# A change to a kernel

A Trainium2 kernel in raw Bass. Each change is traced through the code before it is run; then its result is given, and at the end why.

## The inputs

From the reference program:

~~~python
D_MODEL = 1024
BATCH = 1
SEQ = 256
DEPTH = 1
HEAD_DIM = 64
POOL_WIDTH = D_MODEL // 4
POOL_WINDOWS = (2, 4, 8, 16)
POOL_GROUPS = len(POOL_WINDOWS)
POOL_GROUP_DIM = POOL_WIDTH // POOL_GROUPS
ATTN_WIDTH = D_MODEL - POOL_WIDTH
ATTN_HEADS = ATTN_WIDTH // HEAD_DIM
DILATION_CFG = ((128, 1), (512, 4), (2048, 16))
N_DIL = len(DILATION_CFG)
HEADS_PER_DIL = ATTN_HEADS // N_DIL
ATTN_OUT_WIDTH = HEADS_PER_DIL * HEAD_DIM
IN_PROJ_WIDTH = POOL_WIDTH + 3 * ATTN_WIDTH
OUT_PROJ_WIDTH = POOL_WIDTH + ATTN_OUT_WIDTH
ROT_DIM = HEAD_DIM // 4
ROPE_THETA = 500000.0
D_FF = 11 * D_MODEL // 4
CONV_WIDTH = 3
BLOCK = 128
NORM_EPS = 1e-6
N_MOD = 6
DEPTH_2 = 2
ROPE_THETA_2 = 10000.0
Q_BLOCK = 128
A_HEADS = 8
A_HEAD_DIM = 64
IDX_HEADS = 8
IDX_DIM = 64
DSA_TOPK_MAX = 256
B_HEADS = 8
B_HEAD_DIM = 64
MOBA_BLOCK = 256
MOBA_TOPK = 3
MOBA_Q_CHUNK = 16
EVEN_IN_COLS = int(sum(EVEN_COLS))
EVEN_SPLITS = tuple(int(c) for c in np.cumsum(EVEN_COLS)[:-1])
C_HEADS = 16
def setup_inputs(seed=0):
    out = dict(first_inputs(seed))
    for name, value in second_inputs(seed + 1).items():
        if name != "x":
            out[name + "_2"] = value
    return out
def setup_inputs(seed=0):
    import zlib
    import numpy as np
    out = dict(_drawn_inputs(seed))
    spreads = {}
    factors = {'b_pool': 3.189,
     'conv_b': 4.742,
     'attn_norm_2': 3.709,
     'ffn_norm_2': 8.0,
     'final_norm_2': 2.838,
     'mla_q_norm_2': 8.0,
     'mla_kv_norm_2': 8.0,
     'peer_w_q_2': 3.669,
     'peer_sub_keys_2': 3.68,
     'peer_u_2': 4.106,
     'peer_v_2': 3.675}
    for name, (base, spread) in spreads.items():
        noise = np.random.default_rng([zlib.crc32(name.encode()), seed]).standard_normal(out[name].shape)
        drawn = base * np.exp(spread * noise) if base else spread * noise
        out[name] = __import__('jax').numpy.asarray(drawn.astype(out[name].dtype))
    for name, factor in factors.items():
        out[name] = (out[name] * factor).astype(out[name].dtype)
    return out
~~~

## The kernel

This version passes the check below. Parts that the changes do not touch are left out, as marked.

~~~python
import numpy as np
import concourse.bass as bass
from concourse import mybir
from contextlib import ExitStack
F32 = mybir.dt.float32
U32 = mybir.dt.uint32
I32 = mybir.dt.int32
ALU = mybir.AluOpType
ACT = mybir.ActivationFunctionType
AX = mybir.AxisListType
D = 1024
NEG = -1.0e30
LOW = -3.0e38
EPS = 1e-6
D_FF = 2816
NG = 16
NW = 6
NB = 6
PACE = (296.0, 216.3, 243.3)
C_ID, C_MASK, C_FREQ, C_SGN, C_IOTA, C_END = 0, 128, 1152, 1264, 1376, 1392
PROJ = {
    "win": (D, [(512 * i, 512) for i in range(5)]),
    "hyi": (D, [(0, 512), (512, 128), (640, 512), (1152, 72), (1224, 512), (1736, 512), (2248, 512)]),
    "hyo": (D, [(0, 512), (512, 512)]),
    "mli": (D, [(0, 512), (512, 512), (1024, 32)]),
    "muq": (768, [(512 * i, 512) for i in range(3)]),
    "mkv": (256, [(512 * i, 512) for i in range(4)]),
# ... lines 28 to 33 stand in the diff
def by_vector(l, t, hd, j):
    return j % 2 == 1 and (hd < 4 and not ((l, t) == (0, 0) and hd < 2) or (l, t) == (1, 1))
ROUNDS = [(l, tile, hd) for l in range(2) for tile in range(2) for hd in range(8)]
def order():
    steps = []
    def put(*step):
        steps.append(step)
    def ada():
        for i in range(12):
            put("ada", i, 0)
            yield
            put("ada", i, 1)
            if i not in (0, 4, 8, 10):
                put("total", i - 1)
            if i in (9, 11):
                yield
            if i in (3, 7, 9, 11):
                put("total", i)
                for n in range({3: 0, 7: 6, 9: 8, 11: 10}[i], i + 1):
                    put("finish", n)
            elif i in (5, 6):
                put("finish", i - 1)
            yield
    def projection(name, tiles):
        K, cols = PROJ[name[0]]
        for c in range(len(cols)):
            for k0 in range(0, K // 128, 4):
                for t in tiles:
                    put("mm", name, tiles, c, k0, t)
                    yield 0.85 * min(4, K // 128 - k0)
            for t in tiles:
                put("evac", name, c, t)
    def attention(name, units, cost):
        for u in range(units + 2):
            if u < units:
                put("score", name, u)
            if 1 <= u <= units:
# ... lines 71 to 76 left out
    mods = ada()
    for _ in range(8):
# ... lines 79 to 82 left out
    win = projection(("win",), (0, 1))
    next(win)
    put("mod", "x1")
    put("angles")
    for n, _ in enumerate(win, 1):
# ... lines 88 to 92 left out
    for n, _ in enumerate(attention(("a1",), 8, 1.0)):
# ... lines 94 to 98 left out
    put("wout")
# ... lines 100 to 103 left out
    put("up", 0, 0)
# ... lines 105 to 107 left out
    for ch in range(11):
        put("up", ch, 1)
        if 1 <= ch <= 5:
            next(mods)
        if ch == 5:
            put("gfold")
    put("warm")
    for c in range(2):
        for k in range(22):
            put("down", 0, c, k)
# ... lines 118 to 123 left out
    def down_later():
        for c, ks in ((1, range(8, 22)), (1, range(8)), (0, range(22))):
            for k in ks:
                put("down", 1, c, k)
                yield
    later = down_later()
    for _ in range(14):
        next(later)
    def hybrid(t):
# ... lines 133 to 141 left out
        yield from projection(("hyi", t), (t,))
# ... lines 143 to 148 left out
        yield from projection(("hyo", t), (t,))
    def mla(t):
# ... lines 151 to 158 left out
        yield from projection(("mli", t), (t,))
        put("sq", f"m{t}q")
        put("sq", f"m{t}kv")
        yield 1.0
        put("norm", f"m{t}q")
        put("norm", f"m{t}kv")
        put("lin", t)
        yield from projection(("muq", t), (t,))
        yield from projection(("mkv", t), (t,))
# ... lines 168 to 172 left out
        yield from projection(("mlo", t), (t,))
    def choose(t, l):
# ... lines 175 to 182 left out
        put("keys", t, l)
        def pick(g):
            for part, units in enumerate((3.0, 3.0, 2.5, 2.5, 2.5, 2.5, 0.5)):
                put("pick", t, l, g, part)
                yield units
        picking = iter(())
        for g in range(4):
            for k0 in (0, 4):
                put("mm", ("wq", t, l), (t,), g, k0, t)
                yield 3.4
                for _, units in zip(range(4), picking):
                    yield units
# ... lines 195 to 198 left out
        else:
            left.append(picking)
# ... lines 201 to 203 left out
    for now, past in zip(ROUNDS + [None], [None] + ROUNDS):
        if now == (1, 1, 1):
            waiting = waiting + [("hold",)]
        for j in range(16):
            if now:
                experts.append(waiting + [("u", *now, j)])
                waiting = []
            if past:
                experts.append(waiting + [("v", *past, j)])
# ... lines 213 to 215 left out
    at = [0]
    def upto(n):
        while at[0] < min(n, len(experts)):
            steps.extend(experts[at[0]])
            at[0] += 1
    def together(until, total, *slow):
        first, spent = at[0], 0.0
        for gen in slow:
            for units in gen:
                spent += units or 1.0
# ... lines 226 to 228 left out
    for _ in hy:
        if steps[-1][0] in ("score", "turn", "value"):
            for _ in zip(range(2), later):
# ... lines 232 to 259 left out
def program(nc, a, out):
    ctx = ExitStack()
    with ctx:
        def sb(name, cols, dt=F32):
            return ctx.enter_context(nc.sbuf_tensor(name, [128, cols], dt))
# ... lines 265 to 268 left out
        xs = sb("xs", 2 * D)
        hs = sb("hs", 2 * D)
        hTs = sb("hTs", 8 * 256)
        gains = sb("gains", 3 * D)
        tabs = sb("tabs", 4 * 112)
        small = sb("small", 512)
        wring = sb("wring", NW * 2048)
        gring = sb("gring", NG * D)
# ... lines 277 to 285 left out
        w_landed = [sem(f"w_landed{i}") for i in range(NW + len(HELD))]
# ... lines 287 to 292 left out
        w_read = sem("w_read")
        vec, ada_read, ms_done, h_ready, x_ready, roped, top_ready, angle, gains_free, ones_ready = (
            sem(n) for n in ("vec", "ada_read", "ms_done", "h_ready", "x_ready", "roped", "top_ready", "angle",
                             "gains_free", "ones_ready"))
        gate_in, chosen, dotted, weighted, y_added, row_added = (
            sem(n) for n in ("gate_in", "chosen", "dotted", "weighted", "y_added", "row_added"))
        sq_done, rt_done, exp_done, silu_exp, sin_done, ffn_act, gate_exp, act_done, diag_ready = (
            sem(n) for n in ("sq_done", "rt_done", "exp_done", "silu_exp", "sin_done", "ffn_act", "gate_exp",
                             "act_done", "diag_ready"))
        summed = sem("summed")
        held = sem("held")
        ident = consts[:, C_ID:C_ID + 128]
        def mask(g, t):
            return consts[:, C_MASK + 256 * g + 128 * (1 - t):C_MASK + 256 * g + 256]
        iota = consts[:, C_IOTA:C_IOTA + 16]
        freq = consts[:, C_FREQ:C_FREQ + 112]
        sgn = consts[:, C_SGN:C_SGN + 112]
        x = [xs[:, D * t:D * (t + 1)] for t in range(2)]
        h = [hs[:, D * t:D * (t + 1)] for t in range(2)]
        hT = hTs[:, :].rearrange("p (k s) -> p k s", k=8)
        late = [gains[:, D * i:D * (i + 1)] for i in range(3)]
        norm_cols = small[:, 368:392]
        cc = tabs[:, 0:224].rearrange("p (t c) -> p t c", t=2)
        ss = tabs[:, 224:448].rearrange("p (t c) -> p t c", t=2)
# ... lines 317 to 322 stand in the diff
        gain = late + [gring[:, 13 * D:14 * D]]
        cw = keep[:, 0:128]
        crow = keep[0:8, 128:256]
        cwT = keep[:, 256:344]
        cwT_and_norms = keep[:, 256:368]
        ones = keep[:, 384:512]
        cT8 = small[:, 0:8]
        cact = small[:, 12:20]
        mod = gring[:, 0:6 * D]
        sh_m, sc_m, gt_m, sh_f, sc_f, gt_f = (mod[:, D * i:D * (i + 1)] for i in range(6))
        poolB = gring[:, 6 * D:8 * D].rearrange("p (s g t) -> p s g t", s=2, g=4)
        bp = gring[:, 8 * D:8 * D + 512]
        wp = gring[0:64, 8 * D + 512:8 * D + 768].rearrange("p (g c) -> p g c", g=4)
        accs = [gring[:, 12 * D + 512 * i:12 * D + 512 * i + 512] for i in range(2)]
        proj = keep[:, 1024:6144].rearrange("p (t c) -> p t c", t=2)
        cat = hs[:, 0:1024].rearrange("p (t c) -> p t c", t=2)
        mixT = hs[0:64, 1024:2048].rearrange("p (g t) -> p g t", g=4)
        qkT = work[:, 3072:6144].rearrange("p (b s) -> p b s", b=12)
        angb = work[:, 0:1120].rearrange("p (b t c) -> p b t c", b=5, t=2)
        ybuf = work[:, 3072:5120].rearrange("p (t c) -> p t c", t=2)
        gT = keep[:, 512:512 + 22 * 256].rearrange("p (j s) -> p j s", j=22)
        conv = [work[:, 1024 + 512 * i:1024 + 512 * (i + 1)] for i in range(4)]
        pj = work[:, 3072:5632]
        kT6 = keep[:, 0:1536].rearrange("p (b s) -> p b s", b=6)
# ... lines 347 to 367 left out
        norm_n = {s[1]: n for s, n in counted(("xnorm", "norm")).items() if s[0] == "norm"}
        h_n = {s[1]: n for n, s in enumerate((s for s in steps if s[0] == "mod" or (
            s[0] == "norm" and (s[1][0] in "hcm" or s[1][:3] == "fin"))), 1)}
        x_n = {s[1]: n for s, n in counted(("add",)).items()}
        unit_n = {s[1:]: n for s, n in counted(("score",)).items()}
        chosen_n = {s[1:4]: n for s, n in counted(("pick",)).items() if s[4] == 6}
        chosen_n = {key: n // 7 for key, n in chosen_n.items()}
        gather_n = {s: n - 1 for s, n in counted(("u", "v")).items()}
        gathers = [s for s in steps if s[0] in "uv"]
        dot_n = {s[1:]: n for s, n in counted(("u",)).items()}
        sum_n = {s[1:]: n for n, s in enumerate((s for s in steps if s[0] == "v" and not by_vector(*s[1:])), 1)}
        add_n = {s[1:]: n for n, s in enumerate((s for s in steps if s[0] == "v" and by_vector(*s[1:])), 1)}
        first_sum, last_sum, last_add = set(), set(), {}
        for tile in ((0, 0), (0, 1), (1, 0), (1, 1)):
            sums = [key for key in sum_n if key[0:2] == tile]
            first_sum.add(sums[0])
            last_sum.add(sums[-1])
            last_add[tile] = ([sum_n[sums[-1]]], [n for key, n in add_n.items() if key[0:2] == tile])
        round_n = {r: n for n, r in enumerate(ROUNDS, 1)}
        last_of = [("v", l, t, 7, 15) for l, t in ((0, 0), (0, 1), (1, 0), (1, 1))]
        y_n = {(s[1], s[2]): n for n, s in enumerate(last_of, 1)}
        roped_n = {}
        for s in steps:
            if s[0] == "evac" and (s[1][0], s[2]) == ("win", 3) or s[0] == "mrope" or (
                    s[0] == "evac" and s[1][0] == "hyi" and s[2] < 6):
                roped_n[s] = len(roped_n) + 1
        loads = []
        for s in steps:
            if s[0] == "ada":
                loads.append((s, 1))
            elif s[0] == "mm" and s[5] == s[2][0]:
                loads.append((("mm", s[1], s[3], s[4]), 1))
            elif s[0] == "keys":
                loads.append((s, 1))
            elif s[0] == "wout":
                loads += [(("wout", c, 0), 1) for c in range(2)]
            elif s[0] == "up" and (s[1], s[2]) != (0, 1):
                loads += [(("up", s[1], g), 2) for g in range(2)]
            elif s[0] == "down" and s[1] == 0 and s[3] % 4 == 0:
                loads.append((("down", s[2], s[3]), 1))
        w_at, w_before, tally = {}, {}, [0] * NW
        for n, key in enumerate(HELD):
            w_at[key] = (NW + n, 16)
        ringed = [load for load in loads if load[0] not in HELD]
        for n, (key, parts) in enumerate(ringed):
            tally[n % NW] += 16 * parts
            w_at[key] = (n % NW, tally[n % NW])
            w_before[key] = ringed[n - NW][0] if n >= NW else None
        use = {}
        w_free = {s: (ada_read, 2 * s[1] + s[2] + 1) for s, _ in loads if s[0] == "ada"}
        def norm_small(name):
            m = 2 if name == "x" else 1
            n = 0 if name == "x" else norm_n[name]
            at = 32 + 16 * (n % 8)
            return [small[:, at + m * i:at + m * (i + 1)] for i in range(8)]
        def unit_small(name, u):
            at = 160 + 8 * (unit_n[(name, u)] % 16)
            return small[:, at:at + 8]
        def unit(name, u):
            if name[0] == "a1":
                t, hh = u // 4, u % 4
                segs = []
                for g in range(3):
                    hd = 4 * g + hh
                    r = 64 * (hd % 2)
                    segs.append((qkT[r:r + 64, hd // 2, 128 * t:128 * t + 128], qkT[r:r + 64, 6 + hd // 2, :],
# ... lines 434 to 436 left out
            if name[0] == "ml":
                ob = work[:, 3072:4096]
                return t, [(mqT[:, u, :], mkT[0:96, u, :], lambda kt: mv[:, kt, 64 * u:64 * u + 64],
                            mask(3, t))], float(np.float32(96 ** -0.5)), ob[:, 64 * u:64 * u + 64]
# ... lines 441 to 461 left out
        def tensor_engine(eng):
# ... lines 463 to 476 left out
            def ready(key):
                b, n, _ = use[key]
                pe.wait_ge(emptied[b], n)
            def turn(key, srcs, who=None):
                for i0 in range(0, len(srcs), 4):
                    b, ps = take((*key, i0), who)
                    grp = srcs[i0:i0 + 4]
                    c = grp[0].shape[1]
# ... lines 485 to 491 left out
            def columns():
                pe.wait_ge(l_cols, 80)
                b, ps = take("cols", "vec")
# ... lines 495 to 499 left out
            def hturn(name, *_):
# ... lines 501 to 504 left out
            def lhs_of(name, t):
                cols = slice(128 * t, 128 * t + 128) if name[0] == "win" else slice(0, 128)
                if name[0] == "mkv":
                    return lambda k: hT[:, 6 + k, cols]
                return lambda k: hT[:, k, cols]
            def lhs_ready(name, t):
                key = {"win": ("hT", f"x{t}"), "hyi": ("hT", f"h{t}"), "mli": ("hT", f"m{t}"), "hyo": ("obT", "hy", t),
                       "mlo": ("obT", "ml", t), "muq": ("lin", t), "mkv": ("lin", t)}.get(name[0])
                if name[0] == "wq":
# ... lines 514 to 516 left out
            def mm(name, tiles, c, k0, t):
                K, cols = PROJ[name[0]]
                kt, n = K // 128, cols[c][1]
                nk = min(4, kt - k0)
                if k0 == 0 and t == tiles[0]:
                    for tl in tiles:
                        take(("mm", name, c, tl), "act" if name[0] == "wq" else "vec" if name[0] in (
                            "hyo", "mlo") or name[0] == "hyi" and c < 6 else None)
                b, n_full, _ = use[("mm", name, c, t)]
                ps = PS[:, 512 * b:512 * b + n]
                key = ("mm", name, c, k0)
                s, landed = w_at[key]
                pe.wait_ge(w_landed[s], landed)
                lhs_ready(name, t)
                lhs = lhs_of(name, t)
                for k in range(k0, k0 + nk):
                    ins = pe.e.matmul(ps, lhs(k), slot[s][:, k - k0, 0:n], start=(k == 0), stop=(k == kt - 1))
                if k0 + nk == kt:
# ... lines 535 to 541 left out
            def pool():
                pe.wait_ge(l_pool, 64)
                for t in range(2):
                    ready(("mm", ("win",), 0, t))
# ... lines 546 to 551 left out
                for t in range(2):
                    pe.wait_ge(roped, roped_n[("evac", ("win",), 3, t)])
# ... lines 554 to 562 left out
                for t in range(2):
                    for i0 in (0, 4, 8):
                        ready(("qk", t, i0))
                    for c in (3, 4):
                        ready(("mm", ("win",), c, t))
            def score(name, u):
                t, segs, _, _ = unit(name, u)
                if u == 0 and name[0] == "ml":
# ... lines 571 to 573 left out
                    for c in range(4):
                        ready(("mm", ("mkv", t), c, t))
                nk = 128 * (t + 1)
                for g, (q, k, _, _) in enumerate(segs):
                    b, ps = take(("score", name, u, g), "vec")
                    pe.e.matmul(ps[:, 0:nk], q, k[:, 0:nk], start=True, stop=True).then_inc(full[b], 1)
# ... lines 580 to 583 left out
            def value(name, u):
                t, segs, _, _ = unit(name, u)
# ... lines 586 to 589 left out
                if name[0] == "hy" and u == 0:
                    ready(("mm", ("hyi", t), 6, t))
# ... lines 592 to 601 left out
            def apart(key, lhs, kt, groups, banks):
                for t in range(2):
                    for c in groups:
                        b, ps = take((*key, t, c))
                        for k in range(kt):
                            load = ("wout", c, 0)
                            s, landed = w_at[load]
                            pe.wait_ge(w_landed[s], landed)
                            ins = pe.e.matmul(ps, lhs(k, t), slot[s][:, k % 4, :], start=(k == 0), stop=(k == kt - 1))
                            w_free[load] = (full[b], use[(*key, t, c)][1])
                        ins.then_inc(full[b], 1)
            def wout():
# ... lines 614 to 616 left out
            def down(t, c, k):
                if (t, c, k) == (0, 0, 0):
                    for ch in range(11):
                        ready(("uv", ch))
                if t == 0 and k == 0:
                    take(("dn", c), ("vec", "act")[c])
                load = ("down", c, k - k % 4)
                s, landed = w_at[load]
                pe.wait_ge(w_landed[s], landed)
                first, last = (0, 21) if t == 0 or c == 0 else (8, 7)
                ps = ybank[c] if t else PS[:, 512 * use[("dn", c)][0]:512 * use[("dn", c)][0] + 512]
                ins = pe.e.matmul(ps, gT[:, k, 128 * t:128 * t + 128], slot[s][:, k % 4, :], start=(k == first),
# ... lines 629 to 633 left out
                elif t and load not in HELD and k in (11, 15, 19, 21):
# ... lines 635 to 637 left out
            def up(ch, half):
                if half or ch == 0:
                    if half == 0 or ch:
                        take(("ug", ch), "vec")
                        take(("uv", ch), "vec")
                c0, n = ((0, 128) if half == 0 else (128, 128)) if ch == 0 else (0, 256)
                if ch == 0:
                    for _, i0 in h_groups(f"f{half}"):
                        ready(("hT", f"f{half}", i0))
                for key, off in ((("ug", ch), 0), (("uv", ch), 256)):
                    b, n_full, _ = use[key]
                    for j in range(2):
                        for k in range(8):
                            s, landed = w_at[("up", ch, k // 4)]
                            pe.wait_ge(w_landed[s], landed)
                            ins = pe.e.matmul(PS[:, 512 * b + 256 * j + c0:512 * b + 256 * j + c0 + n],
                                              slot[s][:, k % 4, off + 128 * j:off + 128 * j + 128], hT[:, k, c0:c0 + n],
                                              start=(k == 0), stop=(k == 7))
                    if half or ch:
                        ins.then_inc(full[b], 1)
                        for g in range(2):
                            w_free[("up", ch, g)] = (full[b], n_full)
            def hqk(t):
                taken[2] = 4
                pe.wait_ge(roped, roped_n[("evac", ("hyi", t), 5, t)])
                turn(("hq", t), [pj[:, 128 * i:128 * i + 128] for i in range(12)])
                turn(("hk", t), [pj[:, 1536 + 128 * i:1664 + 128 * i] for i in range(6)])
            def index(t):
                nk = 128 * (t + 1)
# ... lines 667 to 670 left out
                for g in range(8):
                    r = 64 * (g % 2)
                    b, ps = take(("index", t, g), "act")
                    pe.e.matmul(ps[:, 0:nk], hqT[r:r + 64, 4 + g // 2, :], kT6[r:r + 64, 1, 0:nk], start=True,
# ... lines 675 to 680 left out
            def linturn(t):
                pe.wait_ge(h_ready, h_n[f"m{t}kv"])
# ... lines 683 to 687 left out
            def keys(t, l):
                s, landed = w_at[("keys", t, l)]
                pe.wait_ge(w_landed[s], landed)
                kv = wring[:, 2048 * s:2048 * s + 2048].rearrange("p (b c) -> p b c", b=16)
                turn(("ky", t, l), [kv[:, i, :] for i in range(16)], "act")
                w_free[("keys", t, l)] = (full[use[("ky", t, l, 12)][0]], use[("ky", t, l, 12)][1])
            def qturn(t, l, g):
                ready(("mm", ("wq", t, l), g, t))
# ... lines 696 to 718 left out
            does = {"start": start, "columns": columns, "total": total, "mod": hturn, "hT": hturn, "mm": mm, "pool": pool, "score": score,
                    "turn": attturn, "value": value, "cat": catturn, "wout": wout, "up": up, "down": down, "hqk": hqk,
                    "index": index, "obT": obT, "lin": linturn, "mqk": mqk, "keys": keys, "qturn": qturn, "v": expert}
# ... lines 722 to 724 left out
        def emptying(lane, me, copy):
            def arrived(key):
                b, n, _ = use[key]
# ... lines 728 to 732 left out
            def there(key):
                b, n, _ = use[key]
                lane.wait_ge(emptied[b], n)
            def turned(key, n, dst, before=None):
                for i0 in range(0, n, 4):
                    if use[(*key, i0)][2] == me:
# ... lines 739 to 743 left out
                        freed((*key, i0), copy(d, ps[0:d.shape[0], 0:128 * m].rearrange("p (b q) -> p b q", q=128)))
            def hturn(name, *_):
# ... lines 746 to 748 left out
                cols = slice(128 * t, 128 * t + 128) if name[0] in "xf" else slice(0, 128)
                turned(("hT", name), 8, lambda i0, n: hT[:, i0:i0 + n, cols])
            def evac(name, c, t):
                key = ("mm", name, c, t)
                if use[key][2] != me or name[0] in ("hyo", "mlo") or name[0] == "hyi" and c < 6:
                    return
                c0, n = PROJ[name[0]][1][c]
                ps = arrived(key)[:, 0:n]
                if name[0] == "mkv":
# ... lines 758 to 762 left out
                if name[0] == "hyi":
                    freed(key, copy(valv[:, 0:4, t, :], ps.rearrange("p (b w) -> p b w", w=128)))
                    return
                dst = {"win": lambda: proj[:, t, c0:c0 + n], "mli": lambda: lin[:, c0:c0 + n],
                       "muq": lambda: qf[:, c0:c0 + n]}[name[0]]()
# ... lines 768 to 803 left out
        def norm_of(name):
            t = int(name[3] if name[:3] == "fin" else name[1])
            if name[0] in "yg":
                return t, ybuf[:, t, :], D, None, None, h[t]
            if name[0] == "f" and name[:3] != "fin":
                return t, x[t], D, None, None, h[t]
            if name[2:] == "q":
                return t, lin[:, 0:768], 768, None, lin[:, 0:768], h[t][:, 0:768]
            if name[2:] == "kv":
                return t, lin[:, 768:1024], 256, None, lin[:, 768:1024], h[t][:, 768:1024]
            return t, x[t], D, {"c": lambda: late[int(name[2])], "f": lambda: late[2]}.get(
                name[0], lambda: None)(), h[t], h[t]
        def scalar_engine(eng):
            ac = Lane(eng)
            def copy(dst, src):
                return ac.e.activation(dst, src, ACT.Copy)
# ... lines 820 to 831 left out
            def rows_ready(name):
# ... lines 833 to 847 left out
                elif name[0] == "c":
                    for c in range(2):
                        there(("mm", (("hyo", "mlo")[int(name[2])], t), c, t))
                elif name[2:]:
                    for c in range(2):
                        there(("mm", ("mli", t), c, t))
                else:
                    ac.wait_ge(y_added, y_n[(0, t)])
            def norm(name):
                t, src, n, _, _, junk = norm_of(name)
# ... lines 858 to 863 left out
                else:
                    ac.e.activation(junk, src, ACT.Square, accum_out=c[0]).then_inc(sq_done, 1)
# ... lines 866 to 875 left out
            def score(name, u):
                t, segs, scale, _ = unit(name, u)
# ... lines 878 to 881 left out
            def up(ch, half):
                if half:
                    there(("ug", ch))
                    ac.e.activation(conv[ch % 4], conv[ch % 4], ACT.Gelu_apprx_tanh).then_inc(ffn_act, 1)
            def index(t):
                nk = 128 * (t + 1)
                for g in range(8):
                    q = work[:, 3584 + 256 * (g % 2):3584 + 256 * (g % 2) + nk]
# ... lines 890 to 892 left out
                    freed(("index", t, g), ac.e.activation(q, ps[:, 0:nk], ACT.Relu))
            def keys(t, l):
                turned(("ky", t, l), 16, lambda i0, n: kyT[:, i0:i0 + n, :])
            def qturn(t, l, g):
                key = ("mm", ("wq", t, l), g, t)
# ... lines 898 to 905 left out
            def gate(l, t, hd):
                c0 = 128 * t + 16 * hd
                ac.wait_ge(dotted, 16 * round_n[(l, t, hd)])
                ac.e.activation(acts[:, c0:c0 + 16], acts[:, c0:c0 + 16], ACT.Gelu).then_inc(act_done, 1)
# ... lines 910 to 925 left out
            own = {"start": start, "xnorm": xnorm, "sq": norm, "angles": angles, "warm": warm, "score": score, "up": up,
                   "index": index, "keys": keys, "qturn": qturn, "pick": pick, "gate": gate, "v": expert}
# ... lines 928 to 933 left out
        def vector_engine(eng):
# ... lines 935 to 957 left out
            def columns():
                ps = arrived("cols")
                done(e.tensor_copy(cwT, ps[:, 0:88]))
                freed("cols", e.tensor_copy(norm_cols, ps[:, 88:112]))
            def by_gain(key, at):
                for i0 in (0, 4):
                    ps = arrived((*key, i0))
                    freed((*key, i0), e.tensor_tensor(
                        hT[:, i0:i0 + 4, 0:128], ps.rearrange("p (b q) -> p b q", q=128),
                        norm_cols[:, at + i0:at + i0 + 4].unsqueeze(2).to_broadcast([128, 4, 128]), ALU.mult))
# ... lines 968 to 972 left out
            def ada(i, g):
                ac = accs[i % 2]
                s, landed = w_at[("ada", i, g)]
                ve.wait_ge(w_landed[s], landed)
# ... lines 977 to 980 left out
                for k in range(4 * g, 4 * g + 4):
                    if k == 0:
                        ins = e.tensor_scalar(ac, slot[s][:, 0, :], cact[:, 0:1], None, ALU.mult)
                    else:
                        ins = e.scalar_tensor_tensor(ac, slot[s][:, k % 4, :], cact[:, k:k + 1], ac, ALU.mult, ALU.add)
# ... lines 986 to 1002 left out
            def xnorm():
                c = norm_small("x")
                ve.wait_ge(sq_done, 2)
                e.tensor_scalar(c[1], c[0], 1.0 / D, EPS, ALU.mult, ALU.add).then_inc(ms_done, 1)
# ... lines 1007 to 1025 left out
            def norm(name):
                t, src, n, g, dst, _ = norm_of(name)
# ... lines 1028 to 1036 left out
                if g is not None:
                    ve.wait_ge(l_gains2, 48)
                    e.scalar_tensor_tensor(dst, src, c[7], g, ALU.mult, ALU.mult).then_inc(h_ready, 1)
                elif dst is not None:
                    e.tensor_scalar(dst, src, c[7], None, ALU.mult).then_inc(h_ready, 1)
            def add(name):
                t = int(name[1])
                gt = gt_m if name[0] == "y" else gt_f
                if name == "g1":
                    for c in range(2):
                        cols = slice(512 * c, 512 * c + 512)
                        ins = done(e.scalar_tensor_tensor(h[1][:, cols], ybank[c], norm_small(name)[7], gt[:, cols],
# ... lines 1049 to 1055 left out
            def angles():
# ... lines 1057 to 1061 left out
                P2 = 2.0 * np.pi
                C1 = 6.28125
                C2 = float(np.float32(np.round((P2 - C1) * 2 ** 22) / 2 ** 22))
                C3 = float(np.float32(P2 - C1 - C2))
                MG = 12582912.0
                PI = float(np.nextafter(np.float32(np.pi), np.float32(0)))
                ang, n1, r1, r2 = (angb[:, i, :, :] for i in range(4))
                for n, (shift, back) in enumerate(((0.0, 0.0), (0.25, float(np.float32(np.pi / 2)))), 1):
# ... lines 1070 to 1080 left out
            def rope(dst, src, t, which, heads, b1, b2):
# ... lines 1082 to 1088 left out
                done(e.tensor_tensor(va, src, c, ALU.mult))
                done(e.tensor_tensor(vb[:, :, 0:hw], src[:, :, hw:w], s0, ALU.mult))
                return (e.tensor_tensor(vb[:, :, hw:w], src[:, :, 0:hw], s1, ALU.mult),
                        lambda: e.tensor_tensor(dst, va, vb, ALU.add))
            TR16, TR64, TR32 = (0, 16), (16, 64), (80, 32)
            def evac(name, c, t):
                key = ("mm", name, c, t)
                if name[0] == "win" and c == 3:
                    for i in range(4):
                        there(("mm", name, i, t))
                    src = proj[:, t, 256:1792].rearrange("p (h w) -> p h w", w=64)[:, :, 0:16]
                    o = 1024 * t
                    last, total = rope(src, src, t, TR16, 24, work[:, o:o + 384], work[:, o + 512:o + 896])
# ... lines 1102 to 1104 left out
                elif name[0] in ("hyo", "mlo"):
# ... lines 1106 to 1108 left out
                elif name[0] == "hyi" and c < 6:
                    c0 = PROJ["hyi"][1][c][0]
                    at, w = SPOTS[c0]
# ... lines 1112 to 1114 left out
                    dst = pj[:, at:at + w]
                    last, total = rope(dst.rearrange("p (h w) -> p h w", w=64),
                                       ps[:, 0:w].rearrange("p (h w) -> p h w", w=64), t, TR64, w // 64, r1, r2)
                    if c0 == 512:
                        done(last)
                        read = freed(key, e.tensor_copy(val(t, 8), ps[:, 64:128]))
                    elif c0 == 1152:
# ... lines 1122 to 1127 left out
                    if w == 64:
                        ve.wait_ge(*done(total()))
                        e.tensor_copy(pj[:, at + 64:at + 128], dst).then_inc(roped, 1)
# ... lines 1131 to 1136 left out
                    ve.wait_ge(*freed(("py", t), e.tensor_tensor(cat[:, t, 0:256], ps[:, 0:256], bp[:, 0:256], ALU.add)))
                    done(e.tensor_tensor(cat[:, t, 0:256], cat[:, t, 0:256], bp[:, 256:512], ALU.mult))
            def score(name, u):
                t, segs, scale, _ = unit(name, u)
                nk = 128 * (t + 1)
                buf, back = unit_bufs(name, u)[0:2]
                s = unit_small(name, u)
                if name[0] == "hy" and u < 8:
                    sc = work[:, 3072:3072 + nk]
# ... lines 1146 to 1149 left out
                if name[0] == "hy" and u == 8:
                    sc = work[:, 3072:3072 + nk]
                    sel = work[:, 3328:3328 + nk]
# ... lines 1153 to 1158 left out
                for g, (_, _, _, m) in enumerate(segs):
                    ps = arrived(("score", name, u, g))
                    last = freed(("score", name, u, g), e.tensor_tensor_reduce(
                        buf[:, nk * g:nk * g + nk], ps[:, 0:nk], m[:, 0:nk], 1.0, LOW, ALU.add, ALU.max, s[:, g:g + 1]))
# ... lines 1163 to 1172 left out
            def value(name, u):
                t, _, _, dst = unit(name, u)
# ... lines 1175 to 1185 left out
            def up(ch, half):
                if not half:
                    return
                acc_ = conv[ch % 4]
                gate_ps = arrived(("ug", ch))
                for j in range(2):
                    jj = 2 * ch + j
# ... lines 1193 to 1200 left out
                    if j:
                        freed(("ug", ch), ins)
                    else:
                        done(ins)
                ps = arrived(("uv", ch))
                ve.wait_ge(ffn_act, ch + 1)
                freed(("uv", ch), e.tensor_tensor(gT[:, 2 * ch:2 * ch + 2, :],
# ... lines 1208 to 1215 left out
            def index(t):
                nk = 128 * (t + 1)
                sc = work[:, 3072:3072 + nk]
                for g in range(8):
                    q = work[:, 3584 + 256 * (g % 2):3584 + 256 * (g % 2) + nk]
# ... lines 1221 to 1227 left out
                wsc = float(np.float32(8 ** -0.5 * 64 ** -0.5))
                done(e.scalar_tensor_tensor(sc, sc, wsc, mask(3, t), ALU.mult, ALU.add))
            def mrope_key(t):
                there(("mm", ("mli", t), 2, t))
                kr = lin[:, 1024:1056].unsqueeze(1)
                ve.wait_ge(h_ready, h_n[f"m{t}kv"])
# ... lines 1234 to 1237 left out
            def mrope(t):
                for c in range(3):
                    there(("mm", ("muq", t), c, t))
                for c in range(4):
                    there(("mm", ("mkv", t), c, t))
# ... lines 1243 to 1336 left out
            def hold():
                ve.wait_ge(h_ready, h_n["c11"])
                for b in range(2, 6):
                    ve.wait_ge(emptied[b], max(n for bank, n, _ in use.values() if bank == b))
# ... lines 1341 to 1349 left out
            def gate(l, t, hd):
                c0 = 128 * t + 16 * hd
                ve.wait_ge(act_done, round_n[(l, t, hd)])
                ve.wait_ge(chosen, chosen_n[(t, l, hd // 2)])
                e.tensor_tensor(acts[:, c0:c0 + 16], acts[:, c0:c0 + 16], sel_g[:, c0:c0 + 16],
# ... lines 1355 to 1360 left out
                    ve.wait_ge(row_landed[i % NG], 16 * (i // NG + 1))
                    if n > 1:
                        ve.wait_ge(row_added, n - 1)
                    in_x = (l, t) != (1, 1)
                    e.scalar_tensor_tensor(x[t] if in_x or (hd, j) == (7, 15) else vbank, row[i % NG], acts[:, c:c + 1],
                                           x[t] if in_x or (hd, j) == (0, 1) else vbank, ALU.mult,
                                           ALU.add).then_inc(row_added, 1)
                if (hd, j) == (7, 15):
                    sums, adds = last_add[(l, t)]
                    ve.wait_ge(row_added, adds[-1])
                    ve.wait_ge(summed, sums[-1])
                    for n in range(2):
                        xn = x[t][:, 512 * n:512 * n + 512]
                        ins = e.tensor_tensor(xn, ybank[n], xn, ALU.add)
                    ins.then_inc(y_added, 1)
            own = {"start": start, "ada": ada, "finish": finish, "xnorm": xnorm, "xscale": xscale, "norm": norm, "add": add,
                   "angles": angles, "score": score, "value": value, "fold": fold, "up": up, "gfold": gfold,
                   "index": index, "mrope": mrope, "hold": hold, "u": dot, "gate": gate, "v": expert, "pick": pick}
            first = {"mod": modulate, "turn": attturn, "lin": mrope_key}
            own.update({"columns": columns, "hTe": hturn_gain, "lin": linturn})
            after = {"evac": evac, "pool": pool}
            for s in steps:
                for part in (first, does, own, after):
                    if s[0] in part:
# ... lines 1385 to 1397 stand in the diff
            def start():
                group(l_first, (crow, a["c"].rearrange("o (r c) -> (o r) c", c=128)), (ident, a["consts"][:, 0:128]))
                group(l_cols, (cw[0:66, :], a["conv_w"][0].rearrange("t (j c) -> (t j) c", c=128)),
                      (cw[66:88, :], a["conv_b"].rearrange("o (j c) -> (o j) c", c=128)),
                      (cw[88:104, :], a["attn_norm_2"].rearrange("o (j c) -> (o j) c", c=128)),
# ... lines 1403 to 1409 stand in the diff
                          (gain[0], a["g_pre_mix"][0].partition_broadcast(128)))
                if (i, g) == (4, 1):
                    group(l_bias1, (mod[:, 2048:4096], a["b_ada"][0, 2048:4096].partition_broadcast(128)))
                if (i, g) == (8, 1):
                    group(l_gains, (mod[:, 4096:6144], a["b_ada"][0, 4096:6144].partition_broadcast(128)),
                          *((gain[n], a[w][0].partition_broadcast(128)) for n, w in
                            ((1, "g_post_mix"), (2, "g_pre_ffn"), (3, "g_post_ffn"))))
            def xscale():
                group(l_tabs, (consts[:, 128:C_END], a["consts"][:, 128:C_END]), (ipos[:, :], a["pos"]))
            def poolload():
                group(l_pool, (gring[:, 6 * D:8 * D], a["pool_band"]),
                      (bp[:, 0:256], a["b_pool"][0].rearrange("g c -> (g c)").partition_broadcast(128)),
                      (bp[:, 256:512], a["pool_scale"][0].partition_broadcast(128)),
                      (wp, a["w_pool"][0].rearrange("g c d -> c g d")))
# ... lines 1424 to 1442 stand in the diff
                      (late[2], a["final_norm_2"].partition_broadcast(128)))
            def down(t, c, k):
# ... lines 1445 to 1456 stand in the diff
                    sp.wait_ge(h_ready, h_n[name])
                    sp.e.dma_start(out[0, 128 * t:128 * t + 128, :], h[t]).then_inc(stored, 16)
            warms = [0]
            def warm():
                warms[0] += 1
                if warms[0] == 2:
                    gains2()
            does = {"start": start, "ada": ada, "xscale": xscale, "poolload": poolload, "mm": mm, "wout": wout, "up": up,
                    "warm": warm, "down": down, "keys": keys, "norm": norm}
            for s in steps:
                if s[0] in does:
                    does[s[0]](*s[1:])
            sp.wait_ge(stored, 32)
        def gpsimd_engine(eng):
            gp = Lane(eng)
            def gather(kind, table, l, t, hd, j):
                i = gather_n[(kind, l, t, hd, j)]
                c = 128 * t + 16 * hd + j
                if i >= NG:
                    before = gathers[i - NG]
                    if before[0] == "u":
                        gp.wait_ge(dotted, dot_n[before[1:]])
                    elif by_vector(*before[1:]):
# ... lines 1480 to 1501 left out
def shape_constants():
    c = np.zeros((128, C_END), np.float32)
    c[:, C_ID:C_ID + 128] = np.eye(128, dtype=np.float32)
    t = (128 * np.arange(2)[None, :, None] + np.arange(128)[:, None, None])
    s = np.arange(256)[None, None, :]
    d = t - s
    m = np.zeros((128, 4, 2, 256), np.float32)
    for g, ok in enumerate(((d >= 0) & (d <= 128), (d >= 0) & (d % 4 == 0), (d >= 0) & (d % 16 == 0), d >= 0)):
        m[:, g] = np.where(ok, 0.0, NEG)
    c[:, C_MASK:C_MASK + 1024] = m[:, :, 1].reshape(128, 1024)
    f8 = np.float32(500000.0) ** (-np.arange(0, 16, 2, dtype=np.float32) / np.float32(16))
    f32_ = np.float32(1) / (np.float32(10000.0) ** (np.arange(0, 64, 2, dtype=np.float32) / np.float32(64)))
    f16 = np.float32(1) / (np.float32(10000.0) ** (np.arange(0, 32, 2, dtype=np.float32) / np.float32(32)))
    c[:, C_FREQ:C_FREQ + 112] = np.concatenate([f8, f8, f32_, f32_, f16, f16])
    c[:, C_SGN:C_SGN + 112] = np.concatenate([v * np.ones(n) for n in (8, 32, 16) for v in (-1, 1)])
    c[:, C_IOTA:C_IOTA + 16] = np.arange(16)
    tt, sx = np.arange(256)[None, :], np.arange(256)[:, None]
    band = np.zeros((256, 4, 256), np.float32)
    for g, w in enumerate((2, 4, 8, 16)):
        inside = (sx <= tt) & (sx > tt - w)
        band[:, g] = inside / np.minimum(tt + 1, w) - (sx == tt)
    band = band.reshape(2, 128, 4, 256).transpose(1, 0, 2, 3).reshape(128, 2048)
    return {"consts": c, "pool_band": np.ascontiguousarray(band)}
_INS = ["x", "c", "positions", "w_ada", "b_ada", "g_pre_mix", "g_post_mix", "g_pre_ffn", "g_post_ffn", "w_in",
        "w_pool", "b_pool", "pool_scale", "w_out", "w_up", "conv_w", "conv_b", "w_down", "positions_2",
        "attn_norm_2", "ffn_norm_2", "final_norm_2", "hyb_w_in_2", "hyb_w_out_2", "mla_w_in_2", "mla_q_norm_2",
        "mla_kv_norm_2", "mla_w_uq_2", "mla_w_ukv_2", "mla_w_out_2", "peer_w_q_2", "peer_sub_keys_2", "peer_u_2",
        "peer_v_2"]
def kernel(**inputs):
    import concourse.bacc as _bacc
    from concourse import mybir as _mybir
    from concourse.bass_utils import run_bass_kernel_spmd as _run
# ... lines 1534 to 1539 stand in the diff
        v = np.ascontiguousarray(value)
        arrays[f"in_{name}_dram"] = v
        args[name] = nc.dram_tensor(f"in_{name}_dram", v.shape, _mybir.dt.from_np(v.dtype),
                                    kind="ExternalInput").ap()
    out = nc.dram_tensor("out_0_dram", (1, 256, 1024), _mybir.dt.float32, kind="ExternalOutput").ap()
    program(nc, args, out)
    r = _run(nc, [arrays], core_ids=[0])
    return r.results[0]["out_0_dram"]
~~~

## The check

Each version is built for the chip and then run in the instruction-level simulator with its race detector on. The run must end, and the outputs must be finite and agree with the reference within bounds. A version can fail by a data race, a semaphore race, a deadlock, NaN or inf, wrong values, a read of memory that it has not written, or a refusal by the build. The simulator fills memory that was never written with NaN and refuses most reads of bytes that still belong to an earlier tile. The race detector takes semaphore waits and drains, with what follows from them, as order. Queue order serves between TensorE's matmuls and transposes, except in the row-tile case below; on another engine it does not order a compute instruction's write after an earlier compute instruction's read, whatever the distance. It also counts as data races, when nothing orders them, two engines on one PSUM bank and 32-partition quadrant, reads included; two matmuls from different row tiles of one tiling mode into one bank and quadrant; and two Pool instructions in which different Q7 cores both read or both write the same 16 partitions, the cores being counted from each operand's start partition. A wait on an engine's compute instruction covers its earlier compute instructions. Most reads of SBUF or PSUM bytes last written under another tensor's name are refused, padding included.

## Change 1, to the kernel above

~~~diff
--- before.py
+++ after.py
@@ -28,6 +28,36 @@
     "mlo": (D, [(0, 512), (512, 512)]),
     "wq": (D, [(512 * i, 512) for i in range(4)]),
 }
+SOURCE = {"win": "w_in", "hyi": "hyb_w_in_2", "hyo": "hyb_w_out_2", "mli": "mla_w_in_2", "muq": "mla_w_uq_2",
+          "mkv": "mla_w_ukv_2", "mlo": "mla_w_out_2", "wq": "peer_w_q_2"}
+def unit_parts():
+    units = {"w_ada": [(("ada", i, g), 512 * g, 4, ((512 * i, 512),)) for i in range(12) for g in range(2)],
+             "w_out": [(("wout", c, 0), 0, 4, ((512 * c, 512),)) for c in range(2)],
+             "w_up": [(("up", ch, g), 512 * g, 4, ((256 * ch, 256), (D_FF + 256 * ch, 256)))
+                      for ch in range(11) for g in range(2)],
+             "w_down": [(("down", c, k), 128 * k, min(4, 22 - k), ((512 * c, 512),))
+                        for c in range(2) for k in range(0, 22, 4)]}
+    for short, w in SOURCE.items():
+        K, cols = PROJ[short]
+        units[w] = [((short, c, k0), 128 * k0, min(4, K // 128 - k0), (cols[c],))
+                    for c in range(len(cols)) for k0 in range(0, K // 128, 4)]
+    return units
+def unit_places():
+    places = {}
+    for w, units in unit_parts().items():
+        at = 0
+        for key, _, nk, parts in units:
+            n = sum(n for _, n in parts)
+            places[key] = (w, at, nk, n)
+            at += 128 * nk * n
+    return places
+def unit_rows(w, name):
+    flat = []
+    for _, r0, nk, parts in unit_parts()[name]:
+        cols = np.concatenate([w[:, r0:r0 + 128 * nk, c0:c0 + n] for c0, n in parts], 2)
+        cols = cols.reshape(w.shape[0], nk, 128, -1).transpose(0, 2, 1, 3)
+        flat.append(cols.reshape(w.shape[0], -1))
+    return np.concatenate(flat, 1)
 HELD = {("down", 0, 0): 0, ("down", 0, 4): 2, ("down", 0, 8): 6, ("down", 0, 12): 8, ("down", 0, 16): 10,
         ("down", 0, 20): 4, ("down", 1, 0): 12, ("down", 1, 4): 14}
 SPOTS = {0: (0, 512), 512: (1536, 64), 640: (512, 512), 1152: (1664, 64), 1224: (1024, 512), 1736: (1792, 512)}
@@ -317,6 +347,8 @@
         hbank, vbank = PS[:, 1024:2048], PS[:, 2048:3072]
         ybank = [PS[:, 512 * i:512 * (i + 1)] for i in (6, 7)]
         slot = [wring[:, 2048 * i:2048 * (i + 1)].rearrange("p (k n) -> p k n", n=512) for i in range(NW)]
+        flat = [wring[:, 2048 * i:2048 * (i + 1)] for i in range(NW)]
+        flat += [gring[:, D * i:D * i + (1024 if key[2] == 20 else 2048)] for key, i in HELD.items()]
         slot += [gring[:, D * i:D * i + (1024 if key[2] == 20 else 2048)].rearrange("p (k n) -> p k n", n=512)
                  for key, i in HELD.items()]
         row = [gring[:, D * i:D * (i + 1)] for i in range(NG)]
@@ -1385,13 +1417,18 @@
                         part[s[0]](*s[1:])
         def sync_engine(eng):
             sp = Lane(eng)
-            def weights(key, parts):
+            places = unit_places()
+            def weights(key, unit, l=0):
                 s, _ = w_at[key]
                 if w_before.get(key):
                     sp.wait_ge(*w_free[w_before[key]])
-                for col, w, r0, nk, c0, n in parts:
-                    src = w[r0:r0 + 128 * nk, c0:c0 + n].rearrange("(k p) n -> p k n", p=128)
-                    sp.e.dma_start(slot[s][:, 0:nk, col:col + n], src).then_inc(w_landed[s], 16)
+                w, at, nk, n = places[unit]
+                src = a[w][l, at:at + 128 * nk * n].rearrange("(p c) -> p c", p=128)
+                if n == 512:
+                    sp.e.dma_start(flat[s][:, 0:nk * n], src).then_inc(w_landed[s], 16)
+                else:
+                    sp.e.dma_start(slot[s][:, 0:nk, 0:n],
+                                   src.rearrange("p (k n) -> p k n", n=n)).then_inc(w_landed[s], 16)
             def group(landed, *pairs):
                 for dst, src in pairs:
                     sp.e.dma_start(dst, src).then_inc(landed, 16)
@@ -1403,7 +1440,7 @@
                       (cw[104:110, :], a["mla_q_norm_2"].rearrange("o (j c) -> (o j) c", c=128)),
                       (cw[110:112, :], a["mla_kv_norm_2"].rearrange("o (j c) -> (o j) c", c=128)))
             def ada(i, g):
-                weights(("ada", i, g), [(0, a["w_ada"][0], 512 * g, 4, 512 * i, 512)])
+                weights(("ada", i, g), ("ada", i, g))
                 if (i, g) == (3, 1):
                     group(l_x, (x[0], a["x"][0, 0:128, :]), (x[1], a["x"][0, 128:256, :]))
                     group(l_bias0, (mod[:, 0:2048], a["b_ada"][0, 0:2048].partition_broadcast(128)),
@@ -1424,19 +1461,15 @@
             def mm(name, tiles, c, k0, t):
                 if t != tiles[0]:
                     return
-                K, cols = PROJ[name[0]]
-                w = {"win": "w_in", "hyi": "hyb_w_in_2", "hyo": "hyb_w_out_2", "mli": "mla_w_in_2",
-                     "muq": "mla_w_uq_2", "mkv": "mla_w_ukv_2", "mlo": "mla_w_out_2", "wq": "peer_w_q_2"}[name[0]]
                 l = name[2] if name[0] == "wq" else 0
-                weights(("mm", name, c, k0), [(0, a[w][l], 128 * k0, min(4, K // 128 - k0), *cols[c])])
+                weights(("mm", name, c, k0), (name[0], c, k0), l)
             def wout():
                 for c in range(2):
-                    weights(("wout", c, 0), [(0, a["w_out"][0], 0, 4, 512 * c, 512)])
+                    weights(("wout", c, 0), ("wout", c, 0))
             def up(ch, half):
                 if (ch, half) != (0, 1):
                     for g in range(2):
-                        weights(("up", ch, g), [(0, a["w_up"][0], 512 * g, 4, 256 * ch, 256),
-                                                (256, a["w_up"][0], 512 * g, 4, D_FF + 256 * ch, 256)])
+                        weights(("up", ch, g), ("up", ch, g))
             def gains2():
                 sp.wait_ge(gains_free, 1)
                 group(l_gains2, *((late[l], a["ffn_norm_2"][l].partition_broadcast(128)) for l in range(2)),
@@ -1445,12 +1478,12 @@
                 if t == 0 and k % 4 == 0:
                     if ("down", c, k) in HELD:
                         sp.wait_ge(gains_free, 1)
-                    weights(("down", c, k), [(0, a["w_down"][0], 128 * k, min(4, 22 - k), 512 * c, 512)])
+                    weights(("down", c, k), ("down", c, k))
             def keys(t, l):
                 s, _ = w_at[("keys", t, l)]
                 sp.wait_ge(*w_free[w_before[("keys", t, l)]])
                 kv = wring[:, 2048 * s:2048 * s + 2048].rearrange("p (b c) -> p b c", b=16)
-                sp.e.dma_start(kv, a["peer_sub_keys_2"][l].rearrange("h t n c -> n (h t) c")).then_inc(w_landed[s], 16)
+                sp.e.dma_start(kv, a["peer_sub_keys_2"][l]).then_inc(w_landed[s], 16)
             def norm(name):
                 if name[:3] == "fin":
                     t = int(name[3])
@@ -1534,6 +1567,10 @@
     nc = _bacc.Bacc("TRN2", target_bir_lowering=False, num_devices=1, dynamic_dma_scratch_size=8192)
     arrays, args = {}, {}
     given = {n: inputs[n] for n in _INS if n[:9] != "positions"}
+    for w in unit_parts():
+        given[w] = unit_rows(given[w], w)
+    keys = given["peer_sub_keys_2"]
+    given["peer_sub_keys_2"] = keys.transpose(0, 3, 1, 2, 4).reshape(keys.shape[0], 128, 16, 128)
     given["pos"] = np.concatenate([np.asarray(inputs[n]).reshape(2, 128).T for n in ("positions", "positions_2")], 1)
     given.update(shape_constants())
     for name, value in given.items():
~~~

### Trace

1. The diff, in order.
- Hunk 1 adds `SOURCE`, `unit_parts`, `unit_places` and `unit_rows`: host-side packing of the weight matrices into flat rows of units, and the offset table for them.
- Hunk 2 adds `flat`, views of `wring` and of `gring` with the same extents as `slot`.
- Hunk 3 rewrites `weights` in the sync engine: one DMA per call, one `.then_inc(w_landed[s], 16)`, in place of a loop over parts.
- Hunks 4 and 5 change the calls for `ada`, `mm`, `wout` and `up`; the `up` call formerly passed two parts.
- Hunk 6 changes the calls for `down` and `keys`; the `keys` source loses its rearrange.
- Hunk 7 repacks the arrays in `kernel` before the DRAM tensors are declared.

2. Packing against reading. Do element orders agree? `unit_rows` forms `[L, 128*nk, n]`, reshapes to `[L, nk, 128, n]`, transposes to `[L, 128, nk, n]` and flattens. A unit is therefore ordered p, k, n. The load takes `a[w][l, at:at + 128 * nk * n]` as `"(p c) -> p c"`, with c = nk*n, k outer and n inner. `slot[s][:, k, :]` has pitch 512, so for n = 512 a flat write of nk*512 columns matches. First trip: ("ada", 0, 0) has at = 0, nk = 4, n = 512, 262144 elements, dst `flat[s][:, 0:2048]`. Next, ("ada", 0, 1) has at = 262144. Last: ("ada", 11, 1) has at = 23*262144, ending at 24*262144 = 1024*6144, the matrix size. Agreement holds.

3. Narrow units. For `hyi` c = 3, n = 72: the else branch writes `slot[s][:, 0:4, 0:72]` from `src.rearrange("p (k n) -> p k n", n=n)`, shape [128, 4, 72] on both sides. `mli` c = 2 has n = 32 and `hyi` c = 1 has n = 128; both take the same path. The matmul reads `slot[s][:, k - k0, 0:n]`, exactly the written columns. For `muq`, K = 768 gives k0 = 4 with nk = 2, and flat columns 0:1024 are written; the matmul reads k - k0 of 0 and 1. Closed.

4. `down` units: k = 0..20 step 4, and `min(4, 22 - k)` gives 2 at k = 20. ("down", 0, 20) is in `HELD` at 4, and its `flat` view is 1024 wide, equal to 2*512. `flat` index NW + n follows `HELD.items()` order, as `w_at[key] = (NW + n, 16)` does. One part and one increment of 16 agree.

5. `wq` has more than one layer. `unit_rows` keeps `w.shape[0]`, and `l = name[2]` picks the row, while the unit key ("wq", c, k0) is the same for both layers. Closed. The keys: `transpose(0, 3, 1, 2, 4)` gives l, n, h, t, c, and the reshape gives `[l, 128, 16, 128]`; the former view was `"h t n c -> n (h t) c"`. Same order, and `kv` is [128, 16, 128]. Closed.

6. Legality of the new operands: all are DMAs between HBM and SBUF from one queue, with the partition on dim 0 and 128 partitions. No cast occurs, as `np.ascontiguousarray` of float32 feeds float32 tiles. Longer contiguous runs only lower the descriptor count.

7. Semaphore counts. Does every load still bring the total that `w_at` promises? The table is built by `tally[n % NW] += 16 * parts`, from `loads`. For `ada`, `mm`, `keys`, `wout` and `down` the part count is 1, and `weights` or `keys` issues one DMA of 16. For `up` the line is `loads += [(("up", s[1], g), 2) for g in range(2)]`. That line is printed in the kernel and lies in none of the hunks, so parts stays 2 and `tally` rises by 32 per `up` load.

8. What an `up` load now sends. ("up", 0, 0) has parts (0, 256) and (2816, 256), so n = 256 + 256 = 512. `if n == 512` issues `sp.e.dma_start(flat[s][:, 0:nk * n], src).then_inc(w_landed[s], 16)` once. Formerly `for col, w, r0, nk, c0, n in parts` made two DMAs and +32. The data is right: columns 0..255 gate and 256..511 value, as `off` in (0, 256) reads them. Only the increment is short by 16.

9. Following the wait. Let slot s of ("up", 0, 0) stand at T after its earlier loads, all of one part each, being `ada`, `win` or `wout` loads, because no `up` load precedes it. `w_at` gives (s, T + 32). Tensor code in `up(0, 0)`: `s, landed = w_at[("up", ch, k // 4)]`, `pe.wait_ge(w_landed[s], landed)` for j = 0, k = 0. The semaphore reaches T + 16.

10. Can a later load into the same slot fill the gap? The next ring load into s is `ringed[n + 6]`, whose `w_before` is ("up", 0, 0). `weights` first runs `sp.wait_ge(*w_free[w_before[key]])`, and `w_free[("up", ch, g)] = (full[b], n_full)` is set under `if half or ch`. For ch = 0 that increment follows the matmuls of half 1, behind the blocked wait in the same in-order TensorE program. So the refill waits for TensorE, TensorE waits for the refill's increment, and nothing else shown raises `w_landed[s]`; each ring slot has its own semaphore, and the held loads use indices 6 and up.

11. Could the omitted `Lane` lines hide it? They can drop a wait already satisfied, but T + 32 has not been reached by anything, so no redundancy applies. As the DMA page of the Trainium skill states, a DMA issued for a completion count of 16 adds 16 whatever its shape, so the larger transfer does not bring 32.

12. Earlier faults? Before the first `up` the loads are `ada`, `win` and `wout`, whose counts and data close in steps 2, 3 and 7. Slot reuse keeps the same `w_free` wait before the write. No race or wrong value is met sooner on the printed lines.

13. Weighing. The packing, the offsets and the views are consistent. The one fault is the unchanged part count of 2 for `up` against a single +16. It is certain on every schedule: the first `up` matmul waits for T + 32 while the semaphore stays at T + 16, and the slot's next load depends on that matmul. The forecast is a deadlock.

Verdict before the run: it deadlocks (chance of passing: 3 in 100).

### Result

The version deadlocked.

~~~text
DeadlockException: Deadlock detected!
simulate(): machine quiescent with 59 timeline(s) still parked — deadlock:
  core 0 I-10336: parked on SemWait { wait: SyncWait { sync_type: semaphore, id: 126, ant_name: Some("late_down"), wait_mode: sem_ge_imm, wait_value: Some(1), wait_reg: None }, receive_overhead_ns: 8 }
  core 0 I-14528: parked on SemWait { wait: SyncWait { sync_type: semaphore, id: 101, ant_name: Some("full1"), wait_mode: sem_ge_imm, wait_value: Some(16), wait_reg: None }, receive_overhead_ns: 0 }
  core 0 I-455: parked on SemWait { wait: SyncWait { sync_type: semaphore, id: 114, ant_name: Some("w_landed2"), wait_mode: sem_ge_imm, wait_value: Some(112), wait_reg: None }, receive_overhead_ns: 29 }
[cut]
~~~

## Trying a fix

Steps 7 to 10 found this fault. The park on `w_landed2` at `wait_value: Some(112)` fits an `up` load counted as two parts: likely 80 from five earlier loads plus 32, while `weights` now supplies only 96. The table must count one part.

~~~diff
--- before.py
+++ after.py
@@ -435,5 +435,5 @@
                 loads += [(("wout", c, 0), 1) for c in range(2)]
             elif s[0] == "up" and (s[1], s[2]) != (0, 1):
-                loads += [(("up", s[1], g), 2) for g in range(2)]
+                loads += [(("up", s[1], g), 1) for g in range(2)]
             elif s[0] == "down" and s[1] == 0 and s[3] % 4 == 0:
                 loads.append((("down", s[2], s[3]), 1))
~~~

With one part, `tally` rises by 16 for each `up` load, as the single DMA does, so every later threshold of the six ring slots falls to a reachable count. The order of loads, the slots and the `w_free` waits stay as they were. The packed layouts were recounted and agree. The remaining risk is a fault past the deadlock, in loads or code that the stopped run never reached, and it looks small. Chance of passing: 94 in 100.

The patched version passed the check.

The run confirms that one part per `up` load gives reachable counts and that no second fault lay behind the deadlock; the patched version was not run on a chip. The patch cures the fault, adds no order and keeps the whole change. The tries' split of the count into five earlier loads rests on left-out step lines, was marked likely, and was not tested by the run.

## Why change 1 failed

The rule is from the code: on a ring slot's semaphore, where the slot's next load waits for the reads of this one, a wait value must equal the sum of the increments sent up to the load it waits for. In the earlier kernel the loop over parts issued two DMAs for each `up` load, so the promise of two parts was kept. A chip would hang too: the DMA page of the Trainium skill has a completion reach its stated increment, here 16, and its page on hangs lists unsatisfiable semaphore waits as a cause.

The trace in hindsight. Steps 7 and 8 decided it, and they hold: the unchanged part count of 2 set against a single increment of 16. Steps 9 and 10 followed it to the cycle between the waiting TensorE and the slot's refill. The deadlock settles the doubt in step 11 whether the unprinted `Lane` code could hide the gap, a step that rested on left-out lines. The trace named no second fault, and the patched version, which differs from the failing one only in the part count, showed none.

To carry over. When a change merges several DMAs into one, check that the table from which the semaphore wait values are computed counts the new number of increments per load, including lines outside the diff.
